# Gated-recurrence mixers, causal attention and Winograd-style feed-forward layers in split F32R

A Trainium2 kernel in Tile, and a series of changes to it. Each change is traced through the code, then its result is given.

The kernel runs recurrent mixers, causal attention and gated feed-forward blocks over 1024 rows, with most matmul operands split into a rounded F32R half and its remainder, and `mm3` forming three of the four partial products. `pe` multiplies and transposes, `act` and `dve` evacuate PSUM and make most of the splits, `pool` takes some element-wise work, and `nc.sync` moves data between HBM and SBUF. Row stages hold `s4` and `s2` slots, which `up` replaces by pools of its own, while `rawp`, `wp`, `hpool` and the PSUM pool `psp` last throughout. Attention is a generator that scores blocks some steps ahead, transposes one unit per step in `turn_unit` and weighs it one step later in `weigh_unit`, with filler work from other phases in between. Tile derives all semaphores from reads and writes of tiles, and the tiles of one tag take their slots in code order.

## The kernel

This version passes the check below. Parts that the changes do not touch are left out, as marked.

~~~python
from contextlib import ExitStack
import concourse.bass as bass
import concourse.tile as tile
from concourse import mybir
from concourse.masks import make_identity
from concourse._compat import with_exitstack
F32 = mybir.dt.float32
F32R = mybir.dt.float32r
I32 = mybir.dt.int32
BF16 = mybir.dt.bfloat16
U8 = mybir.dt.uint8
AF = mybir.ActivationFunctionType
ALU = mybir.AluOpType
AX = mybir.AxisListType
PSUM = bass.MemoryType.PSUM
DRAM = bass.MemoryType.DRAM
P = 128
D = 1024
T = 1024
KT = D // P
HT = 512
NH = T // HT
DFF = 2816
FT = DFF // P
EPS = 1e-6
NEG = -3.0e38
NSLOT = 23
NHALF = 11
KEY_STEPS, SCORE_STEPS, GATE_STEPS, MIX_STEPS, OUT_STEPS = 26, 8, 14, 20, 20
NORM_STEPS, DOWN_NORM_STEPS, TURN_STEPS = ((36, 46), (36, 30)), (36, 56), 2
AHEAD = 6
HF = FT // 2
PASSES = ((0, 1), (2, 3)), ((0, 1), (2,), (3,))
# ... lines 34 to 54 left out
):
    nc = tc.nc
    act, dve, pe, pool = nc.scalar, nc.vector, nc.tensor, nc.gpsimd
    const = ctx.enter_context(tc.tile_pool(name="const", bufs=1))
    dram = ctx.enter_context(tc.tile_pool(name="dram", bufs=1, space=DRAM))
    small = ctx.enter_context(tc.tile_pool(name="small", bufs=3))
    psp = ctx.enter_context(tc.tile_pool(name="psp", bufs=2, space=PSUM))
    rawp = ctx.enter_context(tc.tile_pool(name="rawp", bufs=3))
    wp = ctx.enter_context(tc.tile_pool(name="wp", bufs=4))
    hpool = ctx.enter_context(tc.tile_pool(name="hpool", bufs=4))
    low = [False]
    pools = {}
    stage = [None]
    def open_stage(**bufs):
        if stage[0] is not None:
            stage[0].close()
        stage[0] = ExitStack()
        pools.clear()
        for name, n in bufs.items():
            pools[name] = stage[0].enter_context(tc.tile_pool(name=name, bufs=n, reuse_waits="tile"))
    def open_rows():
        open_stage(s4=NSLOT, s2=NHALF)
    open_rows()
    def slot(name, shape=(P, D), dt=F32):
        return pools["s4"].tile(list(shape), dt, tag="s4", name=name)
    def half_slot(name, shape=(P, HT), dt=F32):
        return pools["s2"].tile(list(shape), dt, tag="s2", name=name)
    def bank(name):
        return psp.tile([P, HT], F32, tag="b4", name=name, bufs=4)
    def pj():
        return psp.tile([P, HT], F32, tag="pj", name="pj")
    def tr():
        return psp.tile([P, 4, P], F32, tag="tr", name="tr")
    x_rows = [x[0, t * P : (t + 1) * P, :] for t in range(8)]
    out_rows = [out[0, t * P : (t + 1) * P, :] for t in range(8)]
    mids = [
        [dram.tile([P, D], F32, tag=f"mid{i}_{t}", name=f"mid{i}_{t}") for t in range(8)]
        for i in range(3)
    ]
    hidden = [
        {
            nm: [dram.tile([P, n, HT] if n > 1 else [P, HT], F32, tag=f"{nm}_{l}_{f}", name=f"{nm}_{l}_{f}") for f in range(HF)]
            for nm, n in (("a11", 1), ("a2", 2), ("s21", 2), ("s3", 1), ("s4", 1))
        }
        for l in range(2)
    ]
    started = [dram.tile([P, 2, HT], F32, tag=f"started{f}", name=f"started{f}") for f in range(AHEAD)]
    ident = const.tile([P, P], F32, name="ident")
    make_identity(nc, ident)
    later = []
    def after(n, fn):
        later.append([n, fn])
    def run_later(force=False):
        for it in later:
            it[0] -= 1
        while later:
            due = [it for it in later if force or it[0] <= 0]
            if not due:
                break
            for it in due:
                later.remove(it)
                it[1]()
    def rsqrt(v, n, tagp):
        y = small.tile([P, n], F32, tag=f"ry{n}", name=f"ry_{tagp}")
        c = small.tile([P, n], F32, tag=f"rc{n}", name=f"rc_{tagp}")
# ... lines 120 to 128 left out
    def log1p_into(o, e, tmp, tmp2):
        dve.tensor_scalar(out=tmp, in0=e, scalar1=2.0, scalar2=None, op0=ALU.add)
        dve.reciprocal(out=tmp, in_=tmp)
        dve.tensor_tensor(out=tmp, in0=tmp, in1=e, op=ALU.mult)
        dve.tensor_tensor(out=tmp2, in0=tmp, in1=tmp, op=ALU.mult)
        dve.tensor_scalar(out=o, in0=tmp2, scalar1=1.0 / 15.0, scalar2=None, op0=ALU.mult)
        for n in (13, 11, 9, 7, 5, 3):
            dve.scalar_tensor_tensor(out=o, in0=o, scalar=1.0 / n, in1=tmp2, op0=ALU.add, op1=ALU.mult)
        dve.scalar_tensor_tensor(out=o, in0=o, scalar=1.0, in1=tmp, op0=ALU.add, op1=ALU.mult)
    def load_split(src, a, alloc=None):
        b = HT // a
        raw = rawp.tile([P, a, b], F32, tag="raw", name="raw")
        nc.sync.dma_start(out=raw, in_=src)
        if alloc is None:
            hl = wp.tile([P, 2, a, b], F32R, tag="hl", name="hl")
# ... lines 144 to 147 left out
        return hl
    def split(hi, lo, src):
        act.copy(hi, src)
        dve.tensor_tensor(out=lo, in0=src, in1=hi.bitcast(F32), op=ALU.subtract)
    def mm3(o, wh, wl, xh, xl, start, stop, taps=False):
        pe.matmul(o, wh, xh, start=start, stop=False, skip_group_check=taps)
        pe.matmul(o, wh, xl, start=False, stop=False, skip_group_check=taps)
        pe.matmul(o, wl, xh, start=False, stop=stop, skip_group_check=taps)
    def load_cols(w, alloc=None):
        return [load_split(w[i].rearrange("p (k c) -> p k c", k=4), 4, alloc) for i in range(2)]
    def proj_steps(o, wt, h, half):
        hh, hl = h[half]
        for k in range(KT):
            w = wt[k // 4]
            mm3(o, w[:, 0, k % 4], w[:, 1, k % 4], hh[:, k, :], hl[:, k, :], k == 0, k == KT - 1)
            yield
    def proj_cols(o, wt, h, half):
        for _ in proj_steps(o, wt, h, half):
            run_later()
    def new_half(i):
        return tuple(hpool.tile([P, KT, HT], F32R, tag="hT", name=f"h{s}{i}") for s in "hl")
    def new_h():
        return [new_half(i) for i in range(NH)]
    def rows_cols():
        return [hpool.tile([P, KT, HT], F32, tag="hT", name=f"hb{i}") for i in range(NH)]
    def gain_bcast(l, i):
        gs = []
        for n in range(2):
            g = half_slot(f"gain{l}{i}")
            nc.gpsimd.dma_start(out=g, in_=gains[l, i, n * HT : (n + 1) * HT].partition_broadcast(P))
            gs.append(g)
        return gs
    def root(a, b):
        nv, y, c = (small.tile([P, 1], F32, tag=f"r{t}", name=f"r{t}") for t in "vyc")
# ... lines 182 to 191 left out
    def moments(n, parts):
        if n == 1:
            return root(*parts)
        ss = small.tile([P, n], F32, tag=f"m{n}", name="ss")
# ... lines 196 to 202 left out
    def norm_rows(xts, g, spare=None):
        n = len(xts)
        ss = small.tile([P, n], F32, tag=f"ss{n}", name="ss")
# ... lines 206 to 232 left out
    def turn_later(ts, hts, h, n, new=None, gap=TURN_STEPS):
        for i, fn in enumerate(turns(ts, hts, h, new)):
            after(n + gap * i, fn)
    def pre_norm(ts, xts, g, h):
        hts = norm_rows(xts, g)
        turn_later(ts, hts, h, NORM_STEPS[ts[0] // 4][ts[0] // 2 % 2], gap=1 if ts[0] == 6 else TURN_STEPS)
    def tok_proj(half, tiles, wsrc, xsrc, gpost, dst, tail, early, passes=((0, 1, 2, 3),), beside=None, part=None, kept={}, primed=None):
        nk = len(tiles)
        ss0 = small.tile([P, 4], F32, tag="ss0", name="ss0")
        ss1 = small.tile([P, 4], F32, tag="ss1", name="ss1")
        def product(nh, acc, ks):
            for k in ks:
                w = kept[k] if nh and k in kept else load_split(wsrc(k, nh), 1)
                if beside and nh == 0:
                    beside(k)
                at = tiles[k]
                for tt, o in acc.items():
                    ah = at[:, 0, tt * P : (tt + 1) * P]
                    al = at[:, 1, tt * P : (tt + 1) * P]
                    mm3(o, ah, al, w[:, 0, 0], w[:, 1, 0], k == ks[0], k == ks[-1])
                    run_later()
        acc = {tt: bank("dn") for tt in range(4)}
        product(0, acc, range(nk))
        y0, y1 = {}, {}
        for tt in range(4):
            y0[tt] = half_slot("y0")
            act.activation(out=y0[tt], in_=acc[tt], func=AF.Square, accum_out=ss0[:, tt : tt + 1])
            dve.tensor_tensor(out=y0[tt], in0=acc[tt], in1=gpost[0], op=ALU.mult)
        def squares(tts):
            for tt in tts:
                y1[tt] = slot("y1")
                if part:
                    dve.tensor_tensor(out=y1[tt][:, :HT], in0=acc[tt], in1=part[tt], op=ALU.add)
                    acc[tt] = y1[tt][:, :HT]
                junk = half_slot("junk") if len(tts) == 1 else y1[tt][:, HT:]
                act.activation(out=junk, in_=acc[tt], func=AF.Square, accum_out=ss1[:, tt : tt + 1])
        def gains(tts):
            for tt in tts:
                dve.tensor_tensor(out=y1[tt][:, HT:], in0=acc[tt], in1=gpost[1], op=ALU.mult)
        def load_res(tt):
            xt = slot("xt")
            nc.sync.dma_start(out=xt, in_=xsrc[4 * half + tt])
            return xt
        res, rest = {}, []
        for ps in passes:
            if part:
                acc = dict(enumerate([pj(), pj()] + [tr().rearrange("p a b -> p (a b)") for _ in range(2)]))
# ... lines 280 to 290 left out
            for n in range(0, len(ps), 2):
# ... lines 292 to 302 left out
                for i, tt in enumerate(tts):
# ... lines 304 to 312 left out
                    else:
                        nc.sync.dma_start(out=dst[4 * half + tt], in_=y)
                    xts.append(y)
                    spare.append(xt)
                rest.append(tail([4 * half + tt for tt in tts], xts, spare))
        for fn in rest:
            if fn:
                fn()
    def tail_to(hn, g):
        return lambda ts, xts, _: pre_norm(ts, xts, g, hn)
    def combined(raws, begun, busy=pool):
        a11, a12, a21, a22 = raws
        def split_of(src, eng):
            w = wp.tile([P, 2, 4, P], F32R, tag="hl", name="hl")
            act.copy(w[:, 0], src)
            eng.tensor_tensor(out=w[:, 1], in0=src, in1=w[:, 0].bitcast(F32), op=ALU.subtract)
            return w
        def mixed(eng, a, b, op):
            t = pools["ws"].tile([P, 4, P], F32, tag="ws", name="ws")
            eng.tensor_tensor(out=t, in0=a, in1=b, op=op)
            return t
        s1 = mixed(busy, a21, a22, ALU.add)
        if begun:
            s2 = mixed(dve, s1, a11, ALU.subtract)
            yield split_of(s2, dve)
            yield split_of(s1, dve)
            yield split_of(mixed(busy, a11, a21, ALU.subtract), dve)
            yield split_of(mixed(dve, a12, s2, ALU.subtract), dve)
            yield split_of(a22, dve)
            return
        yield split_of(a11, pool)
        yield split_of(s1, dve)
        s2 = mixed(dve, s1, a11, ALU.subtract)
        yield split_of(s2, dve)
        yield split_of(mixed(dve, a12, s2, ALU.subtract), dve)
        yield split_of(mixed(pool, a11, a21, ALU.subtract), dve)
        yield split_of(a12, pool)
        yield split_of(a22, dve)
    def up(l, hb, load_first, begin_down):
        cw = cws[l]
        def operand(own):
            shape = [P, 2, 4, HT]
            if own:
                return pools["ops"].tile(shape, F32R, tag="ops", name="op")
            return hpool.tile(shape, F32R, tag="hT", name="op")
        def split_k(b, k, src, eng=dve):
            act.copy(b[:, 0, k : k + 2], src)
            eng.tensor_tensor(out=b[:, 1, k : k + 2], in0=src, in1=b[:, 0, k : k + 2].bitcast(F32), op=ALU.subtract)
        def raw(f, s, i, own=None):
            own = "uraw" in pools and (s == 0 or own)
            name = "uraw" if own else "raw"
            t = (pools["uraw"] if own else rawp).tile([P, 4, P], F32, tag=name, name=name)
            nc.sync.dma_start(out=t, in_=w_up[l, s * FT + f, i].rearrange("p (k c) -> p k c", k=4))
            return t
        def tap(name="tap"):
            return pools["tap"].tile([P, HT], F32, tag="tap", name=name)
        def room(name):
            tag = "cc" if name == "c" else "cy"
            return pools[tag].tile([P, T], F32, tag=tag, name=name)
        def product(o, a, b, start):
            for k in range(4):
                mm3(o, a[:, 0, k], a[:, 1, k], b[:, 0, k], b[:, 1, k], start and k == 0, k == 3, True)
                run_later()
        def conv(s, f, c):
            ch = s * FT + f
            y = room("y")
            act.activation(out=y, in_=c, func=AF.Identity, scale=cw[:, 2, ch : ch + 1], bias=cw[:, 3, ch : ch + 1])
            for d in (1, 2):
                dve.scalar_tensor_tensor(
                    out=y[:, d:], in0=c[:, : T - d], scalar=cw[:, 2 - d, ch : ch + 1], in1=y[:, d:],
                    op0=ALU.mult, op1=ALU.add,
                )
            return y
        b11, b21 = operand(False), operand(False)
        for i, b in enumerate((b11, b21)):
            for k in (0, 2):
                split_k(b, k, hb[0][:, 4 * i + k : 4 * i + k + 2])
        first = [slice(0, HT), slice(HT, T)]
        order = [f + i * HF for f in range(HF) for i in range(2)]
        for n in range(0, AHEAD, 2):
            ws = [[], []]
            for i in range(2):
                for e, f in enumerate(order[n : n + 2]):
                    a = raw(f, 0, i)
                    w = wp.tile([P, 2, 4, P], F32R, tag="hl", name="hl")
                    act.copy(w[:, 0], a)
                    (dve if n else pool).tensor_tensor(out=w[:, 1], in0=a, in1=w[:, 0].bitcast(F32), op=ALU.subtract)
                    ws[e].append(w)
            xs = []
            for e in range(2):
                y, x, p1 = pj(), bank("x"), half_slot("p1")
                product(y, ws[e][0], b11, True)
                act.copy(x, y)
                act.copy(p1, y)
                nc.sync.dma_start(out=started[n + e][:, 0], in_=p1)
                xs.append(x)
            for e in range(2):
                c1 = half_slot("c1")
                product(xs[e], ws[e][1], b21, False)
                act.copy(c1, xs[e])
                nc.sync.dma_start(out=started[n + e][:, 1], in_=c1)
        run_later(True)
        open_stage(uraw=5, ws=4, cc=3, ops=4, cy=3, tap=4)
        def factors(n):
            f = order[n]
            raws = [raw(f, s, i, n == s == i == 1) for s in range(2) for i in range(2)]
            return combined(raws, n < AHEAD, dve if n < 2 else pool)
        made = [factors(n) for n in range(2)]
        lead = [next(w) for w in made]
        t2, t1, b22 = (operand(True) for _ in range(3))
        room2 = pools["ops"].tile([P, 2, 4, HT], F32, tag="ops", name="m")
        (h11, h21), (h12, h22) = ([[h[:, 4 * i + k : 4 * i + k + 2] for k in (0, 2)] for i in range(2)] for h in hb)
        for n in range(2):
            dve.tensor_tensor(out=h11[n], in0=h12[n], in1=h11[n], op=ALU.subtract)
            m = room2[:, 0, 2 * n : 2 * n + 2]
            dve.tensor_tensor(out=m, in0=h22[n], in1=h11[n], op=ALU.subtract)
            split_k(t2, 2 * n, m)
            dve.tensor_tensor(out=h21[n], in0=h21[n], in1=m, op=ALU.subtract)
        t3, t4 = operand(True), operand(False)
        def rest():
            for b, src in ((t1, h11), (t3, h12), (b22, h22), (t4, h21)):
                for n in range(2):
                    if b is t3:
                        dve.tensor_tensor(out=h12[n], in0=h22[n], in1=h12[n], op=ALU.subtract)
                    split_k(b, 2 * n, src[n])
                yield
# ... lines 439 to 453 left out
        def begin(n):
            p1, c1 = tap("p1"), room("c")
            nc.sync.dma_start(out=p1, in_=started[n][:, 0])
            nc.sync.dma_start(out=c1[:, first[0]], in_=started[n][:, 1])
            return p1, c1
# ... lines 459 to 475 left out
        for n, f in enumerate(order):
            if n == FT - 4:
                load_first()
            if n == 0:
                ws, more = made
                w, w2 = lead
            elif n == 1:
# ... lines 483 to 487 left out
            def ahead():
                nxt.append(next(more))
            c2 = room("c")
            if n < 2:
                y, z, u2, q, c1 = begun[n]
            else:
                y, z, u2, q = pj(), bank("z"), tap("u2"), tap("q")
            def second():
                dve.tensor_tensor(out=c2[:, first[1]], in0=y, in1=q, op=ALU.add)
            def third():
                dve.tensor_tensor(out=c1[:, first[1]], in0=z, in1=u2, op=ALU.add)
            if n < AHEAD:
                if n == 1:
                    w, w2, w3 = early
                elif n:
                    p1, c1 = begin(n)
                    act.copy(y, p1)
                    w = next(ws)
                    product(y, next(take), t2, False)
                    act.copy(u2, y)
                    w2 = next(ws)
                    product(z, next(take), t1, True)
                    act.copy(q, z)
                if n != 1:
                    w3 = next(ws)
                next(others, None)
                product(y, w, t3, False)
# ... lines 515 to 551 left out
    def down(l, xsrc, dst, tail, primed):
# ... lines 553 to 558 left out
        def hold(b):
            held[b] = [hpool.tile([P, 8, HT], F32, tag="hT", name="wd"), None]
        def rest_of(b):
            held[b][1] = slot("we", (P, 2, HT))
            if b // 2 not in tens:
                tens[b // 2] = slot("wf", (P, 2, HT))
        def block(b, k):
            if k < 8:
                return held[b][0][:, k]
            return held[b][1][:, k - 8] if k < 10 else tens[b // 2][:, b % 2]
        def load_row(b, k):
            r0 = (b % 2 * HF + k) * P
            nc.sync.dma_start(out=block(b, k), in_=w_down[l, r0 : r0 + P, b // 2 * HT : (b // 2 + 1) * HT])
        b11, b21, b12, b22 = (lambda k, b=b: block(b, k) for b in range(4))
        rows = [(0, k) for k in (8, 9, 10)] + [(1, k) for k in (8, 9, 10)] + [(b, k) for b in (2, 3) for k in range(HF)]
        def less(out, a, b):
            dve.tensor_tensor(out=out, in0=a, in1=b, op=ALU.subtract)
        def make_t2(k):
            t2[k] = half_slot("t2")
            less(t2[k], b22(k), b11(k))
        def make_t4(k):
            dve.tensor_tensor(out=b21(k), in0=b21(k), in1=b11(k), op=ALU.add)
        products = [
# ... lines 582 to 584 left out
            (lambda k: d["s21"][k][:, 1], b11, lambda k: less(b21(k), b21(k), b22(k))),
            (lambda k: d["s4"][k], b22, lambda k: less(b12(k), b22(k), b12(k))),
            (lambda k: d["s3"][k], b12, make_t4),
        ]
        steps = [(n, k, range(4)) for n in range(6) for k in range(HF)]
        steps += [(6 + p, k, tts) for p, tts in enumerate(passes) for k in range(HF)]
        raws = {}
        def fetch(i):
            n, k, tts = steps[i]
            cs = slice(tts[0] * P, (tts[-1] + 1) * P)
            src = products[n][0](k) if n < 6 else d["a2"][k][:, 1, cs]
            if i < 4:
                r = pools["uraw"].tile([P, 4, P], F32, tag="uraw", name="ar").rearrange("p a b -> p (a b)")
            elif i % 2 or i < 8:
                r = rawp.tile([P, HT], F32, tag="raw", name="ar")
            else:
                r = half_slot("ar")
            r = r[:, : cs.stop - cs.start]
            nc.sync.dma_start(out=r, in_=src)
            raws[i] = r
        def keep(k):
            if k < 4 or last:
                if k % 4 == 0:
                    st["keep"] = hpool.tile([P, 4, 2, HT], F32R, tag="hT", name="kept")
                return st["keep"][:, k % 4]
            return slot("kept", (P, 2, HT), F32R) if k < 8 else None
        def make():
            i = len(made)
            if i == len(steps):
                return
            n, k, tts = steps[i]
            if i >= 4:
                for _ in range(2):
                    if rows:
                        b, kk = rows.pop(0)
                        if held[b] is None:
                            hold(b)
                        if kk >= 8 and held[b][1] is None:
                            rest_of(b)
                        load_row(b, kk)
                while st["fetched"] < min(i + 6, len(steps)):
                    fetch(st["fetched"])
                    st["fetched"] += 1
            if n < 6 and products[n][2]:
                products[n][2](k)
            r = raws.pop(i)
            a = st["ring"][:, i] if i < 4 else st["al"][i % 4]
            w_ = r.shape[-1]
            split(a[:, 0, :w_], a[:, 1, :w_], r)
            if n > 6 and k in kept:
                w = kept[k]
            else:
                w = keep(k) if n == 6 else None
                if w is not None:
                    kept[k] = w
                else:
                    w = wp.tile([P, 2, HT], F32R, tag="hl", name="hl")
                src = products[n][1](k) if n < 6 else b21(k)
                split(w[:, 0], w[:, 1], src)
            made.append((a, w))
        def early():
            st["ring"] = hpool.tile([P, 4, 2, HT], F32R, tag="hT", name="ring")
            for i in range(7):
                fetch(i)
            st["fetched"] = 7
            hold(1)
            for k in range(8):
# ... lines 652 to 655 left out
        def load_first():
            hold(0)
            for k in range(8):
                load_row(0, k)
        def run():
# ... lines 661 to 663 left out
            sums = [[small.tile([P, 4], F32, tag=f"sq{h}{n}", name=f"sq{h}{n}", bufs=1) for n in range(2)] for h in range(2)]
            done = [0]
            def product(accs, start):
                n, _, tts = steps[done[0]]
                for k in range(HF):
                    a, w = made[done[0]]
                    done[0] += 1
                    while len(made) < min(done[0] + 3, len(steps)):
                        make()
                    for j, i in enumerate(tts):
                        cs = slice(j * P, (j + 1) * P)
                        mm3(accs[i], a[:, 0, cs], a[:, 1, cs], w[:, 0], w[:, 1], start and k == 0, k == HF - 1, True)
                        run_later()
            def square(h, n, i, src):
                act.activation(out=half_slot("junk"), in_=src, func=AF.Square, accum_out=sums[h][n][:, i : i + 1])
            def add(i, cs, o):
                dve.tensor_tensor(out=ys[i][:, cs], in0=o, in1=ys[i][:, cs], op=ALU.add)
# ... lines 681 to 737 left out
    def ffn(l, hb, xsrc, dst, tail, primed=None):
        load_first, early, run = down(l, xsrc, dst, tail, primed)
        up(l, hb, load_first, early)
        run()
    fgc = const.tile([P, 3, 4], F32, name="fgc")
    hvec = const.tile([P, 16], F32, name="hvec")
    vec = const.tile([P, 48], F32, name="vec")
    gcol = const.tile([P, KT], F32, name="gcol")
    sph = const.tile([P, 4], F32, name="sph")
    spn = const.tile([P, 4], F32, name="spn")
    cws = [const.tile([P, 4, 2 * FT], F32, name=f"cw{l}") for l in range(2)]
    ones = const.tile([P, P], F32, name="ones")
    fb = const.tile([16, 1], F32, name="fb")
    rh = const.tile([P, 4, 3], F32, name="rh")
    mask = const.tile([P, 4, P], U8, name="mask")
    cmask = const.tile([P, P], U8, name="cmask")
    negs = const.tile([P, P], F32, name="negs")
    hg, rba, rbx = (hvec[:, 4 * i : 4 * i + 4] for i in range(3))
    cvw = vec[:, 16:32].rearrange("p (r h) -> p r h", r=4)
    cvb = vec[:, 32:36]
    def mixer_vectors():
        lbv = vec[:, 0:12].rearrange("p (r h) -> p r h", r=3)
        mx = small.tile([P, 4], F32, tag="mx", name="mx", bufs=1)
        dve.tensor_tensor(out=mx, in0=lbv[:, 0], in1=lbv[:, 1], op=ALU.max)
        dve.tensor_tensor(out=mx, in0=mx, in1=lbv[:, 2], op=ALU.max)
        ex = small.tile([P, 3, 4], F32, tag="ex", name="ex", bufs=1)
        for i in range(3):
            dve.tensor_tensor(out=ex[:, i], in0=lbv[:, i], in1=mx, op=ALU.subtract)
        act.activation(out=ex, in_=ex, func=AF.Exp)
        dve.tensor_tensor(out=mx, in0=ex[:, 0], in1=ex[:, 1], op=ALU.add)
        dve.tensor_tensor(out=mx, in0=mx, in1=ex[:, 2], op=ALU.add)
        dve.reciprocal(out=mx, in_=mx)
        dve.tensor_tensor(out=mx, in0=ex[:, 0], in1=mx, op=ALU.mult)
        for i, (a, b) in enumerate(((0.5, 0.5), (-0.5, 0.5), (0.5, -0.5))):
            dve.tensor_scalar(out=fgc[:, i], in0=mx, scalar1=a, scalar2=b, op0=ALU.mult, op1=ALU.add)
        for dst, src in ((hg, vec[:, 12:16]), (rba, vec[:, 36:40]), (rbx, vec[:, 40:44])):
            dve.tensor_scalar(out=dst, in0=src, scalar1=0.5, scalar2=None, op0=ALU.mult)
    def decay_vectors():
        lam = vec[:, 44:48]
        e = small.tile([P, 4], F32, tag="se", name="se", bufs=1)
        a1 = small.tile([P, 4], F32, tag="sa", name="sa", bufs=1)
        a2 = small.tile([P, 4], F32, tag="sb", name="sb", bufs=1)
# ... lines 780 to 805 left out
    def value(hd, half, i):
        return vals[half][i // 2][:, i % 2, hd * P : (hd + 1) * P]
    def hgrn_blocks(hd):
# ... lines 809 to 811 left out
        def both(nm):
            if nm not in tiles:
                tiles[nm] = slot(nm, (P, NH, HT))
            return tiles[nm]
        def forget(half, o):
            fg = both("fg")[:, half]
            scaled(fg, o, half)
            act.activation(out=fg, in_=fg, func=AF.Tanh, scale=0.5)
            if half:
                decays()
# ... lines 822 to 836 left out
            def turn(half):
                kT = tr()
                for i in range(4):
                    pe.transpose(kT[:, i, :], both("kh")[:, half, i * P : (i + 1) * P], ident)
                act.copy(both("kt")[:, half], kT.rearrange("p a b -> p (a b)"))
            for half in range(NH):
                after(KEY_STEPS + 2 * half, lambda half=half: turn(half))
        def query(half, o):
            q, y = both("q")[:, half], half_slot("s")
            scaled(y, o, half)
            act.activation(out=q, in_=y, func=AF.Tanh, scale=0.5)
            dve.scalar_tensor_tensor(out=q, in0=q, scalar=1.0, in1=y, op0=ALU.add, op1=ALU.mult)
            dve.scalar_tensor_tensor(out=q, in0=q, scalar=0.5, in1=both("fg")[:, half], op0=ALU.mult, op1=ALU.mult)
        def gate(half, o):
            sg = both("sg")[:, half]
            scaled(sg, o, half)
            act.activation(out=sg, in_=sg, func=AF.Tanh, scale=0.5)
            after(SCORE_STEPS, lambda: scores(half))
# ... lines 855 to 886 left out
        def combine(half, states):
# ... lines 888 to 902 left out
            ss = small.tile([P, 4], F32, tag="ss4", name="ss4")
# ... lines 904 to 923 left out
    def rg_x(c):
        cc = slice(c, c + 1)
        bdw = const.tile([P, 2, P], F32, tag="bdw", name="bdw")
# ... lines 927 to 965 left out
        def gelu(half, o):
            gy = half_slot("s")
            scaled(gy, o, half)
            act.activation(out=gy, in_=gy, func=AF.Gelu_apprx_tanh)
            def finish():
                dve.tensor_tensor(out=gy, in0=gy, in1=hs[c][:, half], op=ALU.mult)
                m = mix[4 + c][half] = slot("mix", (P, 2, HT), F32R)
                split(m[:, 0], m[:, 1], gy)
            after(MIX_STEPS, finish)
        return [(20 + c, gelu)]
    def block(evac, halves, wt, new=pj):
        for half in halves:
            o = new()
            for _ in proj_steps(o, wt, h, half):
                run_later()
            evac(half, o)
    rb = slot("rb", (P, NH, HT))
    def scaled(y, o, half):
        dve.tensor_tensor(out=y, in0=o, in1=rb[:, half], op=ALU.mult)
# ... lines 985 to 998 left out
    def root_squares(half, acc):
# ... lines 1000 to 1002 left out
        ss = small.tile([P, 4], F32, tag="rx", name="rx")
# ... lines 1004 to 1009 left out
        def spread():
            o = tr().rearrange("p a b -> p (a b)")
            pe.matmul(o, ones, acc, start=True, stop=True)
            act.copy(rb[:, half], o)
# ... lines 1014 to 1069 left out
    od = [[dram.tile([P, HT], F32, tag=f"od{j}_{i}", name=f"od{j}_{i}") for i in range(NH)] for j in range(8)]
    qa = dram.tile([16, 4, T], F32, tag="qa", name="qa")
    ka = dram.tile([16, 4, T], F32, tag="ka", name="ka")
    zd = dram.tile([16, T], F32, tag="zd", name="zd")
    gs = {}
    def gate_setup():
# ... lines 1076 to 1081 left out
        wr = rawp.tile([P, KT, 16], F32, tag="raw", name="wfr")
# ... lines 1083 to 1110 left out
    def gate_sums():
        z, e, s1, s2, ls = gs["seg"][:5]
        nc.sync.dma_start(out=z, in_=zd.rearrange("h (s c) -> (h s) c", c=P))
        dve.scalar_tensor_tensor(out=e, in0=z, scalar=-1.0, in1=z, op0=ALU.mult, op1=ALU.min)
        act.activation(out=e, in_=e, func=AF.Exp)
        log1p_into(ls, e, s1, s2)
        dve.tensor_scalar(out=z, in0=z, scalar1=0.0, scalar2=None, op0=ALU.min)
        dve.scalar_tensor_tensor(out=ls, in0=ls, scalar=-2.0, in1=z, op0=ALU.mult, op1=ALU.add)
        dve.tensor_tensor_scan(s1, ones, ls, 0.0, ALU.mult, ALU.add)
    def gate_rows():
        s1, pfx, c, crs = gs["seg"][2], gs["seg"][6], gs["seg"][7], gs["crs"]
        off = pj()
        pe.matmul(off[:, 0:2], pfx, s1[:, P - 2 : P], start=True, stop=True)
        offs = small.tile([P, 1], F32, tag="offs", name="offs", bufs=1)
        dve.tensor_copy(offs, off[:, 1:2])
        for n, (sign, dst, r0) in enumerate(((1.0, qa, 2), (-1.0, ka, 0))):
            dve.tensor_scalar(out=c, in0=s1, scalar1=offs, scalar2=sign, op0=ALU.add, op1=ALU.mult)
            split(crs[:, 2 * n], crs[:, 2 * n + 1], c)
            for i in range(2):
                nc.sync.dma_start(
                    out=dst[:, r0 + i, :].rearrange("h (s c) -> h s c", c=P), in_=crs[:, 2 * n + i, :].bitcast(F32)
                )
    pool.memset(negs, 1.0)
    pool.affine_select(
        out=negs, in_=negs, pattern=[[1, P]], compare_op=ALU.is_gt, fill=0.0, base=0, channel_multiplier=-1
    )
    pool.tensor_copy(cmask, negs)
    pool.memset(negs, NEG)
    proj = {}
    bufs = {}
    def qkv_slots(par, nm):
        if (par, nm) not in bufs:
            if nm == "v":
                bufs[par, nm] = [slot("v", (P, 8, P), F32R) for _ in range(2)]
            else:
                bufs[par, nm] = [[slot(f"{nm}{n}", (P, T), F32R) for _ in range(2)] for n in range(2)]
        return bufs[par, nm]
    MINE = [slice(0, 64), slice(64, 128)]
    def evac_q(j, half, o):
        cs = slice(half * HT, (half + 1) * HT)
        q1, q2 = proj[j]["q"]
        for i in range(2):
            mine, oth = MINE[i], MINE[1 - i]
            act.mul(q1[i][mine, cs], o[mine, :], 0.125)
            nc.sync.dma_start(out=q1[i][oth, cs].bitcast(F32), in_=q1[i][mine, cs].bitcast(F32))
            dve.scalar_tensor_tensor(
                out=q2[i][0:64, cs], in0=o[mine, :], scalar=0.125,
                in1=q1[i][mine, cs].bitcast(F32), op0=ALU.mult, op1=ALU.subtract,
            )
    def evac_k(j, half, o):
        cs = slice(half * HT, (half + 1) * HT)
        k1, k2 = proj[j]["k"]
        for i in range(2):
            mine, oth = MINE[i], MINE[1 - i]
            act.copy(k1[i][mine, cs], o[mine, :])
            nc.sync.dma_start(out=k2[i][0:64, cs].bitcast(F32), in_=k1[i][mine, cs].bitcast(F32))
            dve.tensor_tensor(
                out=k1[i][oth, cs], in0=o[mine, :], in1=k1[i][mine, cs].bitcast(F32), op=ALU.subtract
            )
# ... lines 1170 to 1184 left out
    EVAC = {"q": evac_q, "k": evac_k, "v": evac_v}
    COL = {"q": 0, "k": 8, "v": 16}
# ... lines 1187 to 1189 left out
        def fetch(nm):
            alloc = None
            if j == 0 and nm == "v":
                alloc = lambda shape: slot("w0", shape, F32R)
            ws[nm] = load_cols(w_qkv[COL[nm] + j], alloc)
            pr[nm] = qkv_slots(j % 2, nm)
# ... lines 1196 to 1211 left out
    def aug(j):
        for nm, src in (("q", qa), ("k", ka)):
            for i in range(2):
                nc.sync.dma_start(out=proj[j][nm][1][i][64:68, :].bitcast(F32), in_=src[2 * j + i])
    GORD = [(0, 0), (1, 3), (0, 1), (1, 2), (1, 1), (0, 2), (1, 0), (0, 3)]
    GLAST = [(0, 0), (1, 1), (1, 0), (0, 1), (1, 3), (0, 2), (1, 2), (0, 3)]
    LOOK, LOOKLAST = 3, 6
    def attention():
        groups = [(j, i, g4) for j in range(8) for i, g4 in (GORD if j < 7 else GLAST)]
        units, pieces = [], []
        for gi, (j, i, g4) in enumerate(groups):
            first = len(units)
            units += [(gi, u) for u in range(g4 + 1)]
            for b in (2 * g4, 2 * g4 + 1):
                for c0 in range(0, (b + 1) * P, HT):
                    pieces.append([first - (LOOK if j < 7 else LOOKLAST), gi, b, c0])
        nxt, cnt = 10**9, 0
        for pc in reversed(pieces):
            st_ = min(pc[0], nxt)
            if st_ == nxt and cnt == 2:
                st_ -= 1
            cnt = cnt + 1 if st_ == nxt else 1
            nxt = pc[0] = st_
        prs = [{} for _ in groups]
        outs = {}
        pend = []
        def score(gi, b, c0):
            j, i, g4 = groups[gi]
            q1, q2 = (proj[j]["q"][n][i] for n in range(2))
            k1, k2 = (proj[j]["k"][n][i] for n in range(2))
            nk = (b + 1) * P
            qs = slice(b * P, nk)
            st = prs[gi].setdefault(b, {"lgs": []})
            if c0 == 0:
                st["nm"] = small.tile([P, 2], F32, tag="nm", name="nm", bufs=6)
                st["sm"] = small.tile([P, 2], F32, tag="sm", name="sm", bufs=6)
                st["p"] = slot("pl") if b >= 4 else half_slot("ps")
            nm, sm, p = st["nm"], st["sm"], st["p"]
            n = min(HT, nk - c0)
            cs = slice(c0, c0 + n)
            lg = bank("lg")
            pe.matmul(lg[:, :n], q1[:, qs], k1[:, cs], start=True, stop=False)
            pe.matmul(lg[:, :n], q2[0:68, qs], k2[0:68, cs], start=False, stop=True)
            if c0 + n == nk:
                dve.copy_predicated(lg[:, n - P : n], cmask, negs)
            x0 = c0 // HT
            dve.tensor_reduce(
                out=nm[:, x0 : x0 + 1], in_=lg[:, :n], axis=AX.X, op=ALU.max, negate=True
            )
            lgs = st["lgs"]
            lgs.append((lg, n, cs))
            if c0 + n < nk:
                return
            if len(lgs) == 2:
                dve.tensor_tensor(out=nm[:, 0:1], in0=nm[:, 0:1], in1=nm[:, 1:2], op=ALU.min)
            for x0, (lg, n, cs) in enumerate(lgs):
                act.activation(
                    out=p[:, cs], in_=lg[:, :n], func=AF.Exp, bias=nm[:, 0:1], accum_out=sm[:, x0 : x0 + 1]
                )
            if len(lgs) == 2:
                dve.tensor_tensor(out=sm[:, 0:1], in0=sm[:, 0:1], in1=sm[:, 1:2], op=ALU.add)
            dve.reciprocal(out=sm[:, 0:1], in_=sm[:, 0:1])
            dve.tensor_scalar(out=p[:, :nk], in0=p[:, :nk], scalar1=sm[:, 0:1], scalar2=None, op0=ALU.mult)
        def turn_unit(gi, u):
            j, i, g4 = groups[gi]
            pr = [prs[gi][2 * g4 + e2]["p"] for e2 in range(2)]
            last = u == g4
            t = tr().rearrange("p a b -> p (a b)")
            kb = 2 * u
            for e2 in range(2):
                pe.transpose(t[:, e2 * P : e2 * P + P], pr[e2][:, kb * P : kb * P + P], ident)
            n = 256
            for e2 in ((1,) if last else (0, 1)):
                pe.transpose(t[:, n : n + P], pr[e2][:, kb * P + P : kb * P + 2 * P], ident)
                n += P
            pt = [half_slot("pt", (P, HT), F32R) for _ in range(2)]
            split(pt[0][:, :n], pt[1][:, :n], t[:, :n])
            return gi, u, pt, n
        def weigh_unit(gi, u, pt, n):
            j, i, g4 = groups[gi]
            v = proj[j]["v"][i]
            mine, oth = MINE[i], MINE[1 - i]
            last = u == g4
            kb = 2 * u
            if u == 0:
                outs[gi] = bank("o")[:, :256]
            o = outs[gi]
            for s in range(2):
                pe.matmul(
                    o, v[:, kb, :], pt[s][:, 0:256], start=(u == 0 and s == 0), stop=False,
                    skip_group_check=True,
                )
            oc = o[:, 128:256] if last else o
            for s in range(2):
                pe.matmul(
                    oc, v[:, kb + 1, :], pt[s][:, 256:n], start=False, stop=(last and s == 1),
                    skip_group_check=True,
                )
            if last:
                ot = half_slot("ot", (P, 256))
                act.copy(ot[mine, :], o[oth, :])
                dve.tensor_tensor(out=ot[mine, :], in0=o[mine, :], in1=ot[mine, :], op=ALU.add)
                c0 = 256 * (g4 % 2)
                nc.sync.dma_start(out=od[j][g4 // 2][mine, c0 : c0 + 256], in_=ot[mine, :])
        at = 0
        for n in range(len(units) + 1):
            while at < len(pieces) and pieces[at][0] <= n:
                _, gi, b, c0 = pieces[at]
                at += 1
                yield groups[gi][0], "s", n
                score(gi, b, c0)
            if n < len(units):
                yield groups[units[n][0]][0], "t", n
                pend.append(turn_unit(*units[n]))
            if len(pend) == 2 or n == len(units):
                yield groups[pend[0][0]][0], "w", n
                weigh_unit(*pend.pop(0))
    ms = [[None] * 8 for _ in range(NH)]
    part = []
    EARLY = 2
    def load_mix(half, j):
        m = ms[half][j] = slot("m1", (P, 2, HT), F32R)
        oj = rawp.tile([P, HT], F32, tag="raw", name="oj")
        nc.sync.dma_start(out=oj, in_=od[j][half])
        act.copy(m[:, 0], oj)
        pool.tensor_tensor(out=m[:, 1], in0=oj, in1=m[:, 0].bitcast(F32), op=ALU.subtract)
    def out1(k, nh):
        return w_out1[k * P : (k + 1) * P, nh * HT : (nh + 1) * HT].unsqueeze(1)
    def early_out():
        turns = [(t0, k) for t0 in (0, 2) for k in range(7)]
        ready = []
        def fetch():
            t0, k = turns[len(ready)]
            if t0 == 0:
                load_mix(0, k)
            ready.append(load_split(out1(k, 1), 1))
        for _ in range(EARLY):
            fetch()
        for n, (t0, k) in enumerate(turns):
# ... lines 1351 to 1359 left out
            if k == 6:
                y = slot("part", (P, 2, HT))
                for i in range(2):
                    act.copy(y[:, i], acc[i])
                    part.append(y[:, i])
    def fill():
        for j in range(1, 8):
            yield from project(j, [(nm, half) for nm in "qkv" for half in range(NH)])
        for _ in early_out():
            run_later()
            yield
    filler = fill()
    done = [0]
    def more(n=1):
        for _ in range(n):
            if next(filler, 0) == 0:
                return False
            done[0] += 1
        return True
# ... lines 1379 to 1447 left out
_INS = [
# ... lines 1449 to 1451 left out
_OUTS = [((1, 1024, 1024), "float32")]
# ... lines 1453 to 1457 left out
    def blocks(w):
        lead, n = w.shape[:-2], w.shape[-1]
        w = w.reshape(*lead, 2, 4, P, n // P, P)
        d = len(lead)
        return w.transpose(*range(d), d + 3, d, d + 2, d + 1, d + 4).reshape(*lead, n // P, 2, P, 4 * P)
# ... lines 1463 to 1490 left out
def kernel(**inputs):
# ... lines 1492 to 1499 left out
    for name in _INS:
        a = _np.ascontiguousarray(laid[name])
        arrays[f"in_{name}_dram"] = a
        args.append(nc.dram_tensor(f"in_{name}_dram", a.shape, _mybir.dt.from_np(a.dtype), kind="ExternalInput").ap())
    for i, (shape, dtype) in enumerate(_OUTS):
        dt = _mybir.dt.from_np(_np.dtype(dtype))
        args.append(nc.dram_tensor(f"out_{i}_dram", shape, dt, kind="ExternalOutput").ap())
# ... lines 1507 to 1512 left out
~~~

## The check

Each version is built for the chip and then run in the instruction-level simulator with its race detector on. The run must end, and the outputs must be finite and agree with the reference within bounds. A version can fail by a data race (a PSUM bank conflict among them), a semaphore race, a deadlock, NaN or inf, wrong values, a read of memory that it has not written, or a refusal by the build. The simulator fills memory that was never written with NaN and refuses most reads of bytes that still belong to an earlier tile. Tile gives a tile its slot at its first write; tiles of one tag take their slots in the order in which the code first writes them, while other ready work may be reordered; a deadlock over slots is found when the kernel is built.

## Change 1, to the kernel above

~~~diff
--- before.py
+++ after.py
@@ -396,7 +396,7 @@
                     a = raw(f, 0, i)
                     w = wp.tile([P, 2, 4, P], F32R, tag="hl", name="hl")
                     act.copy(w[:, 0], a)
-                    (dve if n else pool).tensor_tensor(out=w[:, 1], in0=a, in1=w[:, 0].bitcast(F32), op=ALU.subtract)
+                    dve.tensor_tensor(out=w[:, 1], in0=a, in1=w[:, 0].bitcast(F32), op=ALU.subtract)
                     ws[e].append(w)
             xs = []
             for e in range(2):
~~~

The low-half subtraction for the first two weight blocks of `up`, which ran on `pool` while `n` was 0, now always runs on `dve`. Two things are to be checked: whether each subtraction on `dve` waits for the `act.copy` that fills `w[:, 0]`, and whether the `raw` and `hl` slots it needs are released without waiting on work queued behind it on `dve`.

`act.copy(w[:, 0], a)` stands one line above the subtraction, which reads `a` and `w[:, 0].bitcast(F32)` and writes `w[:, 1]`. Writer and reader touch the same tile on two engines, so Tile gives `dve` a wait on the copy. `product(y, ws[e][0], b11, True)` reads both halves of `w` and therefore waits for `dve` too.

This loop runs in a row stage, where `"uraw" in pools` is false, so a round's four `raw` tiles share the three slots of `rawp`. The fourth load waits for the first tile's two readers, the copy and the subtraction, both issued before that load. Ahead of them `dve` has the subtractions of `split_k`, which read `hb[0]`, `b11` and `b21` and need no weight tile.

The four `hl` tiles of a round fill `wp`. They are first written as `ws[0][0]`, `ws[1][0]`, `ws[0][1]`, `ws[1][1]`, and the products read them in that order, all before the next round's first write. Every wait points to earlier code, so no circle can form.

Verdict: it passes the check.

Result: the version passed the check.

## Change 2, to the kernel above

~~~diff
--- before.py
+++ after.py
@@ -73,12 +73,20 @@
         for name, n in bufs.items():
             pools[name] = stage[0].enter_context(tc.tile_pool(name=name, bufs=n, reuse_waits="tile"))
     def open_rows():
-        open_stage(s4=NSLOT, s2=NHALF)
-    open_rows()
+        open_stage(s4=NSLOT, s2=NHALF - 4, pt=2)
+    open_stage(s4=NSLOT, s2=NHALF)
+    pair = [None, 0]
     def slot(name, shape=(P, D), dt=F32):
         return pools["s4"].tile(list(shape), dt, tag="s4", name=name)
     def half_slot(name, shape=(P, HT), dt=F32):
         return pools["s2"].tile(list(shape), dt, tag="s2", name=name)
+    def pair_slot(name, dt=F32):
+        if "pt" not in pools:
+            return half_slot(name, dt=dt)
+        if pair[0] is not pools["pt"] or pair[1] == 2:
+            pair[:] = pools["pt"], 0, pools["pt"].tile([P, 2, HT], dt, tag="pt", name=name)
+        pair[1] += 1
+        return pair[2][:, pair[1] - 1]
     def bank(name):
         return psp.tile([P, HT], F32, tag="b4", name=name, bufs=4)
     def pj():
@@ -255,7 +263,7 @@
         product(0, acc, range(nk))
         y0, y1 = {}, {}
         for tt in range(4):
-            y0[tt] = half_slot("y0")
+            y0[tt] = pair_slot("y0")
             act.activation(out=y0[tt], in_=acc[tt], func=AF.Square, accum_out=ss0[:, tt : tt + 1])
             dve.tensor_tensor(out=y0[tt], in0=acc[tt], in1=gpost[0], op=ALU.mult)
         def squares(tts):
@@ -412,7 +420,7 @@
                 act.copy(c1, xs[e])
                 nc.sync.dma_start(out=started[n + e][:, 1], in_=c1)
         run_later(True)
-        open_stage(uraw=5, ws=4, cc=3, ops=4, cy=3, tap=4)
+        open_stage(ops=4, uraw=5, ws=4, tap=4, cc=3, cy=3)
         def factors(n):
             f = order[n]
             raws = [raw(f, s, i, n == s == i == 1) for s in range(2) for i in range(2)]
@@ -493,7 +501,11 @@
             else:
                 y, z, u2, q = pj(), bank("z"), tap("u2"), tap("q")
             def second():
-                dve.tensor_tensor(out=c2[:, first[1]], in0=y, in1=q, op=ALU.add)
+                o = y
+                if n == 1:
+                    o = c2[:, first[1]]
+                    act.copy(o, y)
+                dve.tensor_tensor(out=c2[:, first[1]], in0=o, in1=q, op=ALU.add)
             def third():
                 dve.tensor_tensor(out=c1[:, first[1]], in0=z, in1=u2, op=ALU.add)
             if n < AHEAD:
@@ -598,7 +610,7 @@
             elif i % 2 or i < 8:
                 r = rawp.tile([P, HT], F32, tag="raw", name="ar")
             else:
-                r = half_slot("ar")
+                r = pair_slot("ar")
             r = r[:, : cs.stop - cs.start]
             nc.sync.dma_start(out=r, in_=src)
             raws[i] = r
@@ -628,7 +640,7 @@
             if n < 6 and products[n][2]:
                 products[n][2](k)
             r = raws.pop(i)
-            a = st["ring"][:, i] if i < 4 else st["al"][i % 4]
+            a = st["ring"][:, i % 4] if i < 8 else st["al"][i % 4]
             w_ = r.shape[-1]
             split(a[:, 0, :w_], a[:, 1, :w_], r)
             if n > 6 and k in kept:
~~~

`open_rows` trades four `s2` slots for two paired `pt` tiles used by `y0` and `ar`, `st["ring"]` serves eight steps, stage pools are reordered, and `second` copies `y` at `n == 1`. Two things are to be checked: whether seven `s2` slots serve every `ps`, `pt` and `ot` in attention, and whether each `st["ring"]` block is rewritten only after its earlier step's matmuls.

With `j == 7` beginning at unit 140 and `LOOKLAST` 6, group (0, 0) is scored at step 134, (1, 1) at 135 and (1, 0) at 137. Each takes two `ps` tiles, and the transposes of steps 140, 142 and 143 release them. The scoring of step 137 brings the `ps` tiles to six of the seven `s2` slots, the sixth placed once `weigh_unit` of 136 returns its `pt` pair, and unit 137's `pt[0]` takes the seventh slot.

The `dve` subtraction for `pt[1]` finds no slot. `pt[0]` is held for `weigh_unit` of 137, which also reads `pt[1]`. The first `ps` release needs unit 140's transposes and thus a `tr` tile, of which there are two: unit 137's is held by the waiting subtraction, unit 138's by a split whose `pt` tiles come later in the `s2` order. Units 139 and 140 get none, and the circle closes.

At the second place, `product` makes step i when `done[0]` is i - 2, after step i - 4 issued its `mm3` calls, so Tile orders each `st["ring"]` rewrite behind those reads. The first place stops the build.

Verdict: it deadlocks.

Result: the version deadlocked.

~~~text
DeadlockException: Deadlock detected!
Tile pt_14995 (needed by I-14997, InstTensorTensor from kernel.py::159) is waiting for a slot of tag 's2' of pool 's2' (bufs=7); all of that tag's slots are held by ps_14790, ps_14801, ps_14842, ps_14853, ps_14944, ps_14968, pt_14994.
Tile hl_15118 (needed by I-15119, InstTensorCopy from kernel.py::154) is waiting for a slot of tag 'hl' (without tag= or offset=, a tile's tag is its name) of pool 'wp' (bufs=4); all of that tag's slots are held by hl_14960, hl_15010, hl_15048, hl_15084.
Tile raw_15245 (needed by I-15246, InstDMACopy from kernel.py::149) is waiting for a slot of tag 'raw' (without tag= or offset=, a tile's tag is its name) of pool 'rawp' (bufs=3); all of that tag's slots are held by raw_15116, raw_15161, raw_15208.
[cut]
~~~

## Change 3, to the kernel above

~~~diff
--- before.py
+++ after.py
@@ -73,12 +73,20 @@
         for name, n in bufs.items():
             pools[name] = stage[0].enter_context(tc.tile_pool(name=name, bufs=n, reuse_waits="tile"))
     def open_rows():
-        open_stage(s4=NSLOT, s2=NHALF)
-    open_rows()
+        open_stage(s4=NSLOT, s2=NHALF - 4, pt=2)
+    open_stage(s4=NSLOT, s2=NHALF)
+    pair = [None, 0]
     def slot(name, shape=(P, D), dt=F32):
         return pools["s4"].tile(list(shape), dt, tag="s4", name=name)
     def half_slot(name, shape=(P, HT), dt=F32):
         return pools["s2"].tile(list(shape), dt, tag="s2", name=name)
+    def pair_slot(name, dt=F32):
+        if "pt" not in pools:
+            return half_slot(name, dt=dt)
+        if pair[0] is not pools["pt"] or pair[1] == 2:
+            pair[:] = pools["pt"], 0, pools["pt"].tile([P, 2, HT], dt, tag="pt", name=name)
+        pair[1] += 1
+        return pair[2][:, pair[1] - 1]
     def bank(name):
         return psp.tile([P, HT], F32, tag="b4", name=name, bufs=4)
     def pj():
@@ -255,7 +263,7 @@
         product(0, acc, range(nk))
         y0, y1 = {}, {}
         for tt in range(4):
-            y0[tt] = half_slot("y0")
+            y0[tt] = pair_slot("y0")
             act.activation(out=y0[tt], in_=acc[tt], func=AF.Square, accum_out=ss0[:, tt : tt + 1])
             dve.tensor_tensor(out=y0[tt], in0=acc[tt], in1=gpost[0], op=ALU.mult)
         def squares(tts):
@@ -412,7 +420,7 @@
                 act.copy(c1, xs[e])
                 nc.sync.dma_start(out=started[n + e][:, 1], in_=c1)
         run_later(True)
-        open_stage(uraw=5, ws=4, cc=3, ops=4, cy=3, tap=4)
+        open_stage(ops=4, uraw=5, ws=4, tap=4, cc=3, cy=3)
         def factors(n):
             f = order[n]
             raws = [raw(f, s, i, n == s == i == 1) for s in range(2) for i in range(2)]
@@ -493,7 +501,11 @@
             else:
                 y, z, u2, q = pj(), bank("z"), tap("u2"), tap("q")
             def second():
-                dve.tensor_tensor(out=c2[:, first[1]], in0=y, in1=q, op=ALU.add)
+                o = y
+                if n == 1:
+                    o = c2[:, first[1]]
+                    act.copy(o, y)
+                dve.tensor_tensor(out=c2[:, first[1]], in0=o, in1=q, op=ALU.add)
             def third():
                 dve.tensor_tensor(out=c1[:, first[1]], in0=z, in1=u2, op=ALU.add)
             if n < AHEAD:
@@ -598,7 +610,7 @@
             elif i % 2 or i < 8:
                 r = rawp.tile([P, HT], F32, tag="raw", name="ar")
             else:
-                r = half_slot("ar")
+                r = pair_slot("ar")
             r = r[:, : cs.stop - cs.start]
             nc.sync.dma_start(out=r, in_=src)
             raws[i] = r
@@ -628,7 +640,7 @@
             if n < 6 and products[n][2]:
                 products[n][2](k)
             r = raws.pop(i)
-            a = st["ring"][:, i] if i < 4 else st["al"][i % 4]
+            a = st["ring"][:, i % 4] if i < 8 else st["al"][i % 4]
             w_ = r.shape[-1]
             split(a[:, 0, :w_], a[:, 1, :w_], r)
             if n > 6 and k in kept:
@@ -1245,7 +1257,10 @@
             if c0 == 0:
                 st["nm"] = small.tile([P, 2], F32, tag="nm", name="nm", bufs=6)
                 st["sm"] = small.tile([P, 2], F32, tag="sm", name="sm", bufs=6)
-                st["p"] = slot("pl") if b >= 4 else half_slot("ps")
+                if b == 1:
+                    st["p"] = prs[gi][0]["room"][:, P : 3 * P]
+                else:
+                    st["room"] = st["p"] = slot("pl") if b >= 4 else half_slot("ps")
             nm, sm, p = st["nm"], st["sm"], st["p"]
             n = min(HT, nk - c0)
             cs = slice(c0, c0 + n)
~~~

`open_rows` trades four `s2` slots for two paired `pt` tiles, `st["ring"]` serves eight steps, and `score` puts the probabilities of block 1 in block 0's tile. Two things are to be checked: whether `room[:, P : 3 * P]` stays disjoint from block 0's columns and lives until `turn_unit` reads it, and whether seven `s2` slots serve `ps`, `ot` and both `pt` halves of each pending unit.

Block 0 has `nk` 128 and writes columns 0 to 127 of its tile. Block 1 has `nk` 256 and writes 128 to 383 through `room[:, P : 3 * P]`. The ranges are disjoint, and Tile releases the tile only after its last accessor, a transpose in `turn_unit`. This place holds, and a `g4` 0 group costs one `ps` tile.

For `j == 7`, whose first unit is 140, `LOOKLAST` 6 scores (0, 0) at step 134, (1, 1) at 135, (1, 0) at 137 and (0, 1) at 138. They take 1 + 2 + 1 + 2 = 6 `ps` tiles, and none is released before the transposes of step 140. `weigh_unit` of 137 returns its `pt` pair, then unit 138's `pt[0]` takes the seventh `s2` slot.

Its `pt[1]`, written by the `dve` subtraction in `split`, needs an eighth. `pt[0]` waits for `weigh_unit` of 138, which reads both halves. Unit 140's transposes need a `tr` tile, but the two are held by unit 138, whose subtraction waits, and unit 139, whose `pt` tiles come later in `s2`. Nothing can move.

Verdict: it deadlocks.

Result: the version deadlocked.

~~~text
DeadlockException: Deadlock detected!
Tile pt_15044 (needed by I-15046, InstTensorTensor from kernel.py::159) is waiting for a slot of tag 's2' of pool 's2' (bufs=7); all of that tag's slots are held by ps_14776, ps_14827, ps_14838, ps_14929, ps_15002, ps_15016, pt_15043.
Tile hl_15194 (needed by I-15195, InstTensorCopy from kernel.py::154) is waiting for a slot of tag 'hl' (without tag= or offset=, a tile's tag is its name) of pool 'wp' (bufs=4); all of that tag's slots are held by hl_15032, hl_15068, hl_15102, hl_15147.
Tile raw_15315 (needed by I-15316, InstDMACopy from kernel.py::149) is waiting for a slot of tag 'raw' (without tag= or offset=, a tile's tag is its name) of pool 'rawp' (bufs=3); all of that tag's slots are held by raw_15192, raw_15229, raw_15275.
[cut]
~~~

## Change 4, to the kernel above

~~~diff
--- before.py
+++ after.py
@@ -331,7 +331,7 @@
             t = pools["ws"].tile([P, 4, P], F32, tag="ws", name="ws")
             eng.tensor_tensor(out=t, in0=a, in1=b, op=op)
             return t
-        s1 = mixed(busy, a21, a22, ALU.add)
+        s1 = mixed(pool, a21, a22, ALU.add)
         if begun:
             s2 = mixed(dve, s1, a11, ALU.subtract)
             yield split_of(s2, dve)
~~~

The sum `s1` in `combined` is always formed on `pool`, where the `busy` engine formed it before, so the first two blocks of `order` move from `dve`. Two things are to be checked: whether the `dve` subtraction that makes `s2` waits for `s1` from `pool`, and whether the `ws`, `raw` and `uraw` slots are released in an order that lets both lead generators advance.

`a21` and `a22` are tiles of `rawp` or `uraw`, both in SBUF; the Trainium skill ("PSUM — Partial Sum Buffer") bars GpSimd only from PSUM. `pool` writes `s1` into a `ws` tile, and `mixed(dve, s1, a11, ALU.subtract)` reads that tile on the next line that runs. A write on one engine and a read on another make Tile put a wait on `dve`. `split_of(s1, dve)` gets its waits the same way.

`factors(0)` takes two `uraw` and two `rawp` tiles. `factors(1)` takes three and one, through `n == s == i == 1`. That is 5 of 5 and 3 of 3, so all eight loads can land. The two leads write `s1`, `s2`, `s1`, `s2`, which is 4 of 4 `ws` slots, so neither sum on `pool` waits for a slot that the other generator must free.

Afterwards `split_of(s1, dve)` is the last reader of `s1`. Its release leaves a `ws` slot for `a11` minus `a21`, whose split in turn frees a slot. The sum is the first reader of `a21` and `a22`, ahead of every reader that ends their lives.

Verdict: it passes the check.

Result: the version passed the check.

## Change 5, to the kernel above

This one passes the check and is taken as given; later changes start from it.

~~~diff
--- before.py
+++ after.py
@@ -73,12 +73,20 @@
         for name, n in bufs.items():
             pools[name] = stage[0].enter_context(tc.tile_pool(name=name, bufs=n, reuse_waits="tile"))
     def open_rows():
-        open_stage(s4=NSLOT, s2=NHALF)
-    open_rows()
+        open_stage(s4=NSLOT, s2=NHALF - 4, pt=2)
+    open_stage(s4=NSLOT, s2=NHALF)
+    pair = [None, 0]
     def slot(name, shape=(P, D), dt=F32):
         return pools["s4"].tile(list(shape), dt, tag="s4", name=name)
     def half_slot(name, shape=(P, HT), dt=F32):
         return pools["s2"].tile(list(shape), dt, tag="s2", name=name)
+    def pair_slot(name, dt=F32):
+        if "pt" not in pools:
+            return half_slot(name, dt=dt)
+        if pair[0] is not pools["pt"] or pair[1] == 2:
+            pair[:] = pools["pt"], 0, pools["pt"].tile([P, 2, HT], dt, tag="pt", name=name)
+        pair[1] += 1
+        return pair[2][:, pair[1] - 1]
     def bank(name):
         return psp.tile([P, HT], F32, tag="b4", name=name, bufs=4)
     def pj():
@@ -255,7 +263,7 @@
         product(0, acc, range(nk))
         y0, y1 = {}, {}
         for tt in range(4):
-            y0[tt] = half_slot("y0")
+            y0[tt] = pair_slot("y0")
             act.activation(out=y0[tt], in_=acc[tt], func=AF.Square, accum_out=ss0[:, tt : tt + 1])
             dve.tensor_tensor(out=y0[tt], in0=acc[tt], in1=gpost[0], op=ALU.mult)
         def squares(tts):
@@ -412,7 +420,7 @@
                 act.copy(c1, xs[e])
                 nc.sync.dma_start(out=started[n + e][:, 1], in_=c1)
         run_later(True)
-        open_stage(uraw=5, ws=4, cc=3, ops=4, cy=3, tap=4)
+        open_stage(ops=4, uraw=5, ws=4, tap=4, cc=3, cy=3)
         def factors(n):
             f = order[n]
             raws = [raw(f, s, i, n == s == i == 1) for s in range(2) for i in range(2)]
@@ -493,7 +501,11 @@
             else:
                 y, z, u2, q = pj(), bank("z"), tap("u2"), tap("q")
             def second():
-                dve.tensor_tensor(out=c2[:, first[1]], in0=y, in1=q, op=ALU.add)
+                o = y
+                if n == 1:
+                    o = c2[:, first[1]]
+                    act.copy(o, y)
+                dve.tensor_tensor(out=c2[:, first[1]], in0=o, in1=q, op=ALU.add)
             def third():
                 dve.tensor_tensor(out=c1[:, first[1]], in0=z, in1=u2, op=ALU.add)
             if n < AHEAD:
@@ -598,7 +610,7 @@
             elif i % 2 or i < 8:
                 r = rawp.tile([P, HT], F32, tag="raw", name="ar")
             else:
-                r = half_slot("ar")
+                r = pair_slot("ar")
             r = r[:, : cs.stop - cs.start]
             nc.sync.dma_start(out=r, in_=src)
             raws[i] = r
@@ -628,7 +640,7 @@
             if n < 6 and products[n][2]:
                 products[n][2](k)
             r = raws.pop(i)
-            a = st["ring"][:, i] if i < 4 else st["al"][i % 4]
+            a = st["ring"][:, i % 4] if i < 8 else st["al"][i % 4]
             w_ = r.shape[-1]
             split(a[:, 0, :w_], a[:, 1, :w_], r)
             if n > 6 and k in kept:
@@ -1245,7 +1257,10 @@
             if c0 == 0:
                 st["nm"] = small.tile([P, 2], F32, tag="nm", name="nm", bufs=6)
                 st["sm"] = small.tile([P, 2], F32, tag="sm", name="sm", bufs=6)
-                st["p"] = slot("pl") if b >= 4 else half_slot("ps")
+                if b == 1:
+                    st["p"] = prs[gi][0]["room"][:, P : 3 * P]
+                else:
+                    st["room"] = st["p"] = slot("pl") if b >= 4 else half_slot("ps")
             nm, sm, p = st["nm"], st["sm"], st["p"]
             n = min(HT, nk - c0)
             cs = slice(c0, c0 + n)
@@ -1284,8 +1299,8 @@
             for e2 in ((1,) if last else (0, 1)):
                 pe.transpose(t[:, n : n + P], pr[e2][:, kb * P + P : kb * P + 2 * P], ident)
                 n += P
-            pt = [half_slot("pt", (P, HT), F32R) for _ in range(2)]
-            split(pt[0][:, :n], pt[1][:, :n], t[:, :n])
+            pt = pools["pt"].tile([P, 2, HT], F32R, tag="pt", name="pt")
+            split(pt[:, 0, :n], pt[:, 1, :n], t[:, :n])
             return gi, u, pt, n
         def weigh_unit(gi, u, pt, n):
             j, i, g4 = groups[gi]
@@ -1294,23 +1309,16 @@
             last = u == g4
             kb = 2 * u
             if u == 0:
-                outs[gi] = bank("o")[:, :256]
+                outs[gi] = bank("o").rearrange("p (s c) -> p s c", s=2)
             o = outs[gi]
-            for s in range(2):
-                pe.matmul(
-                    o, v[:, kb, :], pt[s][:, 0:256], start=(u == 0 and s == 0), stop=False,
-                    skip_group_check=True,
-                )
-            oc = o[:, 128:256] if last else o
-            for s in range(2):
-                pe.matmul(
-                    oc, v[:, kb + 1, :], pt[s][:, 256:n], start=False, stop=(last and s == 1),
-                    skip_group_check=True,
-                )
+            pe.matmul(o, v[:, kb, :], pt[:, :, 0:256], start=(u == 0), stop=False, skip_group_check=True)
+            oc = o[:, :, 128:256] if last else o
+            pe.matmul(oc, v[:, kb + 1, :], pt[:, :, 256:n], start=False, stop=last, skip_group_check=True)
             if last:
                 ot = half_slot("ot", (P, 256))
-                act.copy(ot[mine, :], o[oth, :])
-                dve.tensor_tensor(out=ot[mine, :], in0=o[mine, :], in1=ot[mine, :], op=ALU.add)
+                act.copy(ot[mine, :], o[oth, 0])
+                for s in range(2):
+                    dve.tensor_tensor(out=ot[mine, :], in0=o[mine, s], in1=ot[mine, :], op=ALU.add)
                 c0 = 256 * (g4 % 2)
                 nc.sync.dma_start(out=od[j][g4 // 2][mine, c0 : c0 + 256], in_=ot[mine, :])
         at = 0
~~~

## Change 6, on top of change 5

~~~diff
--- before.py
+++ after.py
@@ -762,8 +762,7 @@
     fb = const.tile([16, 1], F32, name="fb")
     rh = const.tile([P, 4, 3], F32, name="rh")
     mask = const.tile([P, 4, P], U8, name="mask")
-    cmask = const.tile([P, P], U8, name="cmask")
-    negs = const.tile([P, P], F32, name="negs")
+    causal = const.tile([P, HT], BF16, name="causal")
     hg, rba, rbx = (hvec[:, 4 * i : 4 * i + 4] for i in range(3))
     cvw = vec[:, 16:32].rearrange("p (r h) -> p r h", r=4)
     cvb = vec[:, 32:36]
@@ -1142,12 +1141,11 @@
                 nc.sync.dma_start(
                     out=dst[:, r0 + i, :].rearrange("h (s c) -> h s c", c=P), in_=crs[:, 2 * n + i, :].bitcast(F32)
                 )
-    pool.memset(negs, 1.0)
+    pool.memset(causal, 0.0)
     pool.affine_select(
-        out=negs, in_=negs, pattern=[[1, P]], compare_op=ALU.is_gt, fill=0.0, base=0, channel_multiplier=-1
+        out=causal[:, HT - P :], in_=causal[:, HT - P :], pattern=[[-1, P]], compare_op=ALU.is_ge, fill=NEG,
+        base=0, channel_multiplier=1,
     )
-    pool.tensor_copy(cmask, negs)
-    pool.memset(negs, NEG)
     proj = {}
     bufs = {}
     def qkv_slots(par, nm):
@@ -1253,10 +1251,10 @@
             k1, k2 = (proj[j]["k"][n][i] for n in range(2))
             nk = (b + 1) * P
             qs = slice(b * P, nk)
-            st = prs[gi].setdefault(b, {"lgs": []})
+            st = prs[gi].setdefault(b, {})
             if c0 == 0:
                 st["nm"] = small.tile([P, 2], F32, tag="nm", name="nm", bufs=6)
-                st["sm"] = small.tile([P, 2], F32, tag="sm", name="sm", bufs=6)
+                st["sm"] = small.tile([P, 1], F32, tag="sm", name="sm", bufs=6)
                 if b == 1:
                     st["p"] = prs[gi][0]["room"][:, P : 3 * P]
                 else:
@@ -1267,26 +1265,18 @@
             lg = bank("lg")
             pe.matmul(lg[:, :n], q1[:, qs], k1[:, cs], start=True, stop=False)
             pe.matmul(lg[:, :n], q2[0:68, qs], k2[0:68, cs], start=False, stop=True)
-            if c0 + n == nk:
-                dve.copy_predicated(lg[:, n - P : n], cmask, negs)
-            x0 = c0 // HT
-            dve.tensor_reduce(
-                out=nm[:, x0 : x0 + 1], in_=lg[:, :n], axis=AX.X, op=ALU.max, negate=True
+            last = c0 + n == nk
+            dve.tensor_tensor_reduce(
+                out=p[:, cs], in0=lg[:, :n], in1=causal[:, HT - n :] if last else causal[:, 0:1].to_broadcast([P, n]),
+                scale=-1.0, scalar=nm[:, 0:1] if c0 else -NEG, op0=ALU.add, op1=ALU.min,
+                accum_out=nm[:, 1:2] if c0 else nm[:, 0:1],
             )
-            lgs = st["lgs"]
-            lgs.append((lg, n, cs))
-            if c0 + n < nk:
+            if not last:
                 return
-            if len(lgs) == 2:
-                dve.tensor_tensor(out=nm[:, 0:1], in0=nm[:, 0:1], in1=nm[:, 1:2], op=ALU.min)
-            for x0, (lg, n, cs) in enumerate(lgs):
-                act.activation(
-                    out=p[:, cs], in_=lg[:, :n], func=AF.Exp, bias=nm[:, 0:1], accum_out=sm[:, x0 : x0 + 1]
-                )
-            if len(lgs) == 2:
-                dve.tensor_tensor(out=sm[:, 0:1], in0=sm[:, 0:1], in1=sm[:, 1:2], op=ALU.add)
-            dve.reciprocal(out=sm[:, 0:1], in_=sm[:, 0:1])
-            dve.tensor_scalar(out=p[:, :nk], in0=p[:, :nk], scalar1=sm[:, 0:1], scalar2=None, op0=ALU.mult)
+            least = nm[:, 1:2] if c0 else nm[:, 0:1]
+            act.activation(out=p[:, :nk], in_=p[:, :nk], func=AF.Exp, scale=-1.0, bias=least, accum_out=sm)
+            dve.reciprocal(out=sm, in_=sm)
+            dve.tensor_scalar(out=p[:, :nk], in0=p[:, :nk], scalar1=sm, scalar2=None, op0=ALU.mult)
         def turn_unit(gi, u):
             j, i, g4 = groups[gi]
             pr = [prs[gi][2 * g4 + e2]["p"] for e2 in range(2)]
~~~

`score` replaces predicated masking and max reduction with `tensor_tensor_reduce`, which adds `causal`, writes negated logits to `p` and keeps a running minimum; one in-place `Exp` follows. Two things are to be checked: whether the masked, scaled values and the minimum seeded from `nm` give the same softmax, and whether a `pl` slot can be free at the first piece's write, now earlier than `Exp`.

`causal` is 0 in columns 0 to 383. In the last 128, `affine_select` keeps 0 where row minus column is at least 0 and fills `NEG` elsewhere. `causal[:, HT - n :]` lays that triangle on a last piece's final 128 columns, the diagonal block. Masked entries of `p` lie near 3e38, finite in BF16 and FP32. The minimum starts at `-NEG`, and a second piece continues from `nm[:, 0:1]` into `nm[:, 1:2]`, so `least` is minus the row maximum. `Exp` with `scale=-1.0` and that bias gives the shifted exponentials, 0 where masked, and `sm` sums all `nk` columns.

A `pl` block has two pieces, and its group four. The backward loop allows two pieces per step, so each block's pair falls on one step, for instance 3, 3, 4, 4 for the fourth group. `turn_unit` and `weigh_unit` come after both, so no attention line between the first write and `Exp` takes or releases an `s4` slot. The `yield` between them can only put a filler tile behind `pl`. While `qkv_slots` holds 20 of the 23 `s4` slots, the second `pl` of a group can wait for transposes of the same or the next step, as it did before at `Exp`. Those transposes need a `tr` tile, which the split of the unit two before returns, and that split stands ahead of the waiting write. Each `lg` bank goes free after its own read, so no more banks are held than before.

Verdict: it passes the check.

Result: the version passed the check.

## Change 7, on top of change 5

~~~diff
--- before.py
+++ after.py
@@ -73,7 +73,7 @@
         for name, n in bufs.items():
             pools[name] = stage[0].enter_context(tc.tile_pool(name=name, bufs=n, reuse_waits="tile"))
     def open_rows():
-        open_stage(s4=NSLOT, s2=NHALF - 4, pt=2)
+        open_stage(s4=NSLOT, s2=NHALF - 6, pt=3)
     open_stage(s4=NSLOT, s2=NHALF)
     pair = [None, 0]
     def slot(name, shape=(P, D), dt=F32):
@@ -1257,10 +1257,7 @@
             if c0 == 0:
                 st["nm"] = small.tile([P, 2], F32, tag="nm", name="nm", bufs=6)
                 st["sm"] = small.tile([P, 2], F32, tag="sm", name="sm", bufs=6)
-                if b == 1:
-                    st["p"] = prs[gi][0]["room"][:, P : 3 * P]
-                else:
-                    st["room"] = st["p"] = slot("pl") if b >= 4 else half_slot("ps")
+                st["p"] = slot("pl") if b >= 4 else half_slot("ps")
             nm, sm, p = st["nm"], st["sm"], st["p"]
             n = min(HT, nk - c0)
             cs = slice(c0, c0 + n)
~~~

`open_rows` now gives five `s2` slots and three `pt` tiles, and `score` again takes a separate half slot for block 1's probabilities. Two things are to be checked: whether five `s2` slots serve the `ps` tiles that `score` holds ahead together with `ot` from `weigh_unit`, and whether they also serve the gain, `t2` and `junk` tiles of `down` and `tok_proj` in code order.

For `j == 7`, whose first unit is 140, `LOOKLAST` 6 scores (0, 0) at step 134, (1, 1) at 135, (1, 0) at 137 and (0, 1) at 138. Each takes two `ps` tiles, the first of which go free with the transposes of step 140. At step 137 four of the five `s2` slots are held, block 0 of (1, 0) takes the fifth, and block 1's `Exp` waits with its `lg` bank still held.

Step 138 fills two more `lg` banks, whose `ps` tiles queue behind that one. The fourth `b4` bank is the `o` of `j == 6`, group (0, 3), open until unit 139 is weighed. The first `lg` of step 139 therefore waits on `pe`. `tc.manual_schedule` keeps `pe` in code order here, so unit 140's transposes, issued later, stay behind it. `Exp` waits for those transposes, they for `lg`, and `lg` for `Exp`.

At the second place `y0` and `ar` use `pt`, which leaves gains, `t2` and `junk` to `s2`. The circle needs none of them.

Verdict: it deadlocks.

Result: the version deadlocked.

~~~text
DeadlockException: Deadlock detected!
Tile ps_14614 (needed by I-14620, InstActivation from kernel.py::1280) is waiting for a slot of tag 's2' of pool 's2' (bufs=5); all of that tag's slots are held by ps_14443, ps_14454, ps_14492, ps_14503, ps_14590.
Tile lg_14713 (needed by I-14714, InstMatmult from kernel.py::1265) is waiting for a slot of tag 'b4' of pool 'psp' (bufs=4); all of that tag's slots are held by lg_14615, lg_14662, lg_14676, o_14643.
Tile raw_14918 (needed by I-14919, InstDMACopy from kernel.py::149) is waiting for a slot of tag 'raw' (without tag= or offset=, a tile's tag is its name) of pool 'rawp' (bufs=3); all of that tag's slots are held by raw_14796, raw_14838, raw_14874.
[cut]
~~~
